# A change to a kernel

A Trainium2 kernel in raw Bass. Each change is traced through the code before it is run; then its result is given, and at the end why.

## The inputs

From the reference program:

~~~python
D_MODEL = 1024
BATCH = 1
SEQ = 256
DEPTH = 1
N_RET_HEADS = 8
RET_HEAD_DIM = D_MODEL // N_RET_HEADS
RET_WIDTH = N_RET_HEADS * RET_HEAD_DIM
RET_CHUNK = 128
ROPE_BASE = 10000.0
CONV_WIDTH = D_MODEL
CONV_GROUPS = 8
CONV_K = 3
FFN_HIDDEN = -(-8 * D_MODEL // (3 * 256)) * 256
EPS = 1e-6
N_MOD = 6
IN_SPLITS = [RET_WIDTH, RET_WIDTH, RET_WIDTH, RET_WIDTH,
             CONV_WIDTH, CONV_WIDTH, CONV_WIDTH,
             D_MODEL, D_MODEL]
IN_COLS = sum(IN_SPLITS)
DEPTH_2 = 2
CHUNK = 64
N_MIXERS = 2
N_RWKV = (DEPTH_2 + 1) // 2
N_MLSTM = DEPTH_2 // 2
NEG = -1e30
RW_HEAD = 64
RW_HEADS = D_MODEL // RW_HEAD
LORA_W = 64
LORA_A = 64
LORA_G = 160
RW_SEGS = (D_MODEL, LORA_W, D_MODEL, D_MODEL, LORA_A, LORA_G)
RW_IN = sum(RW_SEGS)
GN_EPS = 64e-5
ML_HEADS = 8
ML_QK = D_MODEL // 2 // ML_HEADS
ML_V = D_MODEL // ML_HEADS
ML_QKW = 2 * ML_HEADS * ML_QK
ML_VW = ML_HEADS * ML_V
ML_IN = ML_QKW + 2 * ML_VW + 2 * ML_HEADS
CONV_W = 4
GATE_CAP = 15.0
def setup_inputs(seed=0):
    out = dict(first_inputs(seed))
    for name, value in second_inputs(seed + 1).items():
        if name != "x":
            out[name + "_2"] = value
    return out
def setup_inputs(seed=0):
    import zlib
    import numpy as np
    out = dict(_drawn_inputs(seed))
    spreads = {}
    factors = {'ada_b': 3.178,
     'norm_mix_g': 8.0,
     'norm_ffn_g': 64.0,
     'final_norm_g': 2.8,
     'rw_w2_2': 8.0,
     'rw_a0_2': 8.0,
     'rw_k_k_2': 46.748,
     'rw_k_a_2': 23.237,
     'rw_gn_w_2': 31.853,
     'rw_gn_b_2': 64.0,
     'ml_conv_b_2': 8.0,
     'ml_b_i_2': 64.0,
     'ml_hn_w_2': 35.489,
     'ret_w_out': 4.312}
    for name, (base, spread) in spreads.items():
        noise = np.random.default_rng([zlib.crc32(name.encode()), seed]).standard_normal(out[name].shape)
        drawn = base * np.exp(spread * noise) if base else spread * noise
        out[name] = __import__('jax').numpy.asarray(drawn.astype(out[name].dtype))
    for name, factor in factors.items():
        out[name] = (out[name] * factor).astype(out[name].dtype)
    return out
~~~

## The kernel

This version passes the check below. Parts that the changes do not touch are left out, as marked.

~~~python
from contextlib import ExitStack
import concourse.bass as bass
import numpy as np
from concourse import mybir
F32 = mybir.dt.float32
F32R = mybir.dt.float32r
I32 = mybir.dt.int32
ALU = mybir.AluOpType
ACT = mybir.ActivationFunctionType
P = 128
D = 1024
T = 256
NF = D // P
PLANE = NF * T
FFN = 2816
NH = FFN // P
EPS = 1e-6
GN_EPS = 64e-5
KAPPA = float(np.exp(-0.5))
CH = 64
LEVELS = 5
CAP = 15.0
RING = 4
KT = 4
COLS = 512
SLOT = KT * COLS
NPLANES = 15
C_ID, C_ONE, C_BLK, C_MASK, C_LVL = 0, 128, 256, 384, 640
C_CAUS = C_LVL + 128 * (LEVELS + 1)
C_FREQ = C_CAUS + P
C_ZERO = C_FREQ + 2
NCONST = C_ZERO + 64
TWO_PI = (6.28125, 0.0019350051879882812, 3.019916050561733e-07)
VECS = [("c", 8), ("c_2", 8), ("ada_b", 48), ("ada_b_2", 96), ("norm_mix_g", 8), ("norm_ffn_g", 8),
# ... lines 35 to 37 left out
VOFF = {}
# ... lines 39 to 42 left out
NVEC = _n
def shape_constants():
# ... lines 45 to 53 left out
    for lv in range(LEVELS + 1):
        half = 1 << lv
        off = (s // (2 * half) == t // (2 * half)) & (s % (2 * half) < half) & (t % (2 * half) >= half)
        c[:, C_LVL + lv * P:C_LVL + (lv + 1) * P] = off
    c[:, C_CAUS:C_CAUS + P] = s <= t
# ... lines 59 to 66 left out
    for k in range(NF):
        sel[k, k, :] = 1.0
    return c, dec, sel.reshape(NF, NF * P)
def build(nc, d):
    ctx = ExitStack()
    with ctx:
        def sb(name, shape, dt=F32):
            return ctx.enter_context(nc.sbuf_tensor(name, shape, dt))
        sems = {}
        def S(name):
            if name not in sems:
                sems[name] = ctx.enter_context(nc.semaphore(name))
            return sems[name]
        ring = sb("ring", [P, RING, SLOT])
        whi = sb("whi", [P, 2, SLOT], F32R)
        wlo = sb("wlo", [P, 2, SLOT], F32R)
        X = sb("X", [P, NF, T])
        cst = sb("cst", [P, NCONST])
        vec = sb("vec", [P, NVEC])
        mods = sb("mods", [P, 3, 48])
        silu_c = sb("silu_c", [P, 16])
        nscale = sb("nscale", [P, NF])
        gateb = sb("gateb", [NF, 2])
        tiny = sb("tiny", [P, 1])
        adaacc = sb("adaacc", [P, COLS])
        rs = sb("rs", [P, T])
        state = sb("state", [P, NF, P])
        pend = sb("pend", [P, NF, 4])
        parts_r = {}
        for first, n in ((0, 1), (1, 1), (2, 1), (3, 1), (4, 1), (5, 1), (2, 3), (5, 3)):
            with ExitStack() as at_plane:
                if first:
                    at_plane.enter_context(nc.sbuf_tensor(f"below{first}_{n}", [P, first, PLANE], F32))
                parts_r[first, n] = at_plane.enter_context(nc.sbuf_tensor(f"parts{first}_{n}", [P, n, PLANE], F32R))
        arena = sb("arena", [P, NPLANES, PLANE])
        acc = [ctx.enter_context(nc.psum_tensor(f"acc{b}", [P, 1024], F32)) for b in range(2)]
        aux = [ctx.enter_context(nc.psum_tensor(f"aux{b}", [P, 512], F32)) for b in range(4)]
        def pl(i):
            return arena[:, i, :].rearrange("p (f t) -> p f t", t=T)
        def plr(i):
            return parts_r[i, 1][:, 0, :].rearrange("p (f t) -> p f t", t=T)
        def bcast(ap, n):
            return ap.rearrange("p (a t) -> p a t", a=1).to_broadcast([ap.shape[0], n, ap.shape[1]])
        def cc(o, n=P):
            return cst[:, o:o + n]
        def V(name, i=0, n=1, rows=P):
            return vec[0:rows, VOFF[name] + i:VOFF[name] + i + n]
        ident, ones, blk = cc(C_ID), cc(C_ONE), cc(C_BLK)
        block = ctx.enter_context(nc.Block())
        acc_jobs, aux_jobs = {}, {}
        def wait_filled(e, kind, name):
            a, n = (acc_jobs, 2) if kind == "acc" else (aux_jobs, 4)
            a = a[name]
            e.wait_ge(S(f"{kind}_filled{a % n}"), a // n + 1)
            return (acc if kind == "acc" else aux)[a % n]
        def drained(kind, name):
            a, n = (acc_jobs, 2) if kind == "acc" else (aux_jobs, 4)
            return S(f"{kind}_drained{a[name] % n}")
        def wait_drained(e, kind, name):
            a, n = (acc_jobs, 2) if kind == "acc" else (aux_jobs, 4)
            a = a[name]
            e.wait_ge(S(f"{kind}_drained{a % n}"), a // n + 1)
        slots = []
        freed = {}
        split_of, used = [], []
        ada_slots = []
        job_last = {}
        after_job = {}
        def add_slot(kind, dst, srcs):
            slots.append((kind, dst, srcs))
            return len(slots) - 1
        def landed(e, j):
            n = sum(len(slots[i][2]) for i in range(j % RING, j + 1, RING))
            e.wait_ge(S(f"w_landed{j % RING}"), 16 * n)
        def rows_of(w, k0, n, c0, ncols):
            return (P, 0, n, ncols, w[k0 * P:(k0 + n) * P, c0:c0 + ncols].rearrange("(k p) n -> p k n", p=P))
        def ada_group():
            g = len(ada_slots)
            if g < 36:
                w = (d["ada_w"][0], d["ada_w_2"][0], d["ada_w_2"][1])[g // 12]
                ada_slots.append([add_slot("ada", None, [rows_of(w, KT * j, KT, (g % 12) * COLS, COLS)])
                                  for j in range(2)])
        A_IN, B_IN = (0, 1), (2, 3)
        HID_HI, HID_LO = 2, 5
        AR = arena[:, 4:6, :].rearrange("p a n -> p (a n)").rearrange("p (f g r t) -> p f g r t", f=NF, g=2, r=2)
        MM = arena[:, 11:15, :].rearrange("p a n -> p (a n)").rearrange("p (h q) -> p h q", q=512)
        TI = arena[:, 2, :].rearrange("p (h t) -> p h t", t=P)
        TT = arena[:, 3, :].rearrange("p (h t) -> p h t", t=P)
        NM = arena[:, 1, 0:1024].rearrange("p (b n) -> p b n", n=512)
        UU = arena[:, 1, 1024:2048].rearrange("p (b n) -> p b n", n=512)
        BTOK, KTOK = arena[:, 9, 0:1024], arena[:, 9, 1024:2048]
        XSA = arena[:, 2, 0:1024]
        SAT = arena[:, 2, 1024:2048]
        dec = arena[:, 11:13, :].rearrange("p a n -> p (a n)")[:, 0:NF * 384].rearrange("p (h t) -> p h t", t=384)
        cosb, sinb = arena[:, 12, 1024:1280], arena[:, 12, 1280:1536]
        posi = arena[:, 12, 1536:1792].bitcast(I32)
        pbuf = arena[:, 4, 0:768].rearrange("p (b t) -> p b t", t=384)
        lora = state[:, :, :].rearrange("p f v -> p (f v)").rearrange("p (b t) -> p b t", t=T)
        selm = arena[0:NF, 7, 0:1024].rearrange("p (h t) -> p h t", t=P)
        ucol = arena[:, 7, 1024:1040]
        gts = arena[0:NF, 8, 0:2048].rearrange("p (b t) -> p b t", t=T)
        dbuf = arena[:, 9, 0:1920].rearrange("p (b t) -> p b t", t=384)
        ebuf = arena[:, 10, 0:1024].rearrange("p (b t) -> p b t", t=T)
        silug = arena[:, 8, :].rearrange("p (b m t) -> p b m t", b=2, t=T)
        prod = arena[:, 9, :].rearrange("p (b m t) -> p b m t", b=2, t=T)
        def hid(base):
            return parts_r[base, 3][:, :, :].rearrange("p a n -> p (a n)")[:, 0:NH * T].rearrange(
                "p (f t) -> p f t", t=T)
        def tok(plane):
            return arena[:, plane, :].rearrange("p (g n) -> p g n", g=2)
        FW = [512] * 5 + [256]
        def level_steps(lv):
            steps = [("u", 0), ("u", 1), ("v", 0), ("u", 2), ("v", 1), ("t", 0), ("u", 3), ("v", 2), ("t", 1),
                     ("v", 3), ("t", 2), ("t", 3)]
            return [st for st in steps if lv < LEVELS or st[0] != "t"]
        @block.tensor
        def _(pe):
            n_used, n_in = [0], [0]
            def begin(kind, name):
                jobs, n = (acc_jobs, 2) if kind == "acc" else (aux_jobs, 4)
                a = jobs[name] = len(jobs)
                if a >= n:
                    pe.wait_ge(S(f"{kind}_drained{a % n}"), a // n)
                return (acc if kind == "acc" else aux)[a % n], S(f"{kind}_filled{a % n}"), a // n + 1
            def mm(out, lhsT, rhs, start, stop):
                return pe.matmul(out, lhsT, rhs, start=start, stop=stop, skip_group_check=True)
            def ada_reduce(g):
                ps, filled, _ = begin("aux", f"ada{g}")
                pe.wait_ge(S("ada_summed"), g + 1)
                for m in range(4):
                    last = mm(ps[:, m:m + 1], adaacc[:, m * P:(m + 1) * P], ones[:, 0:1], m == 0, True)
                last.then_inc(filled, 1)
            def new_input(n=NF):
                base = n_in[0]
                n_in[0] += n
                return lambda k: pe.wait_ge(S("in_ready"), base + k + 1)
            streamed = []
            def stream(name, w, c0, ncols, nk, x_hi, x_lo, ready=None, tiles=None, srcs=None, reuse=None):
                tiles = tiles or [(m * P, P, m) for m in range(ncols // P)]
                todo = []
                if reuse is not None:
                    todo = [(0, nk, reuse)]
                else:
                    for k0 in range(0, nk, KT if ncols > 256 else 8):
                        n = min(KT if ncols > 256 else 8, nk - k0)
                        src = srcs if srcs else [rows_of(w, k0, n, c0, ncols)]
                        todo.append((k0, n, add_slot("split" if x_lo is not None else "raw", None, src)))
                ps, filled, nth = begin("acc", name)
                for k0, n, j in todo:
                    if x_lo is not None:
                        q = len(split_of)
                        split_of.append(j)
                        pe.wait_ge(S("w_hi"), q + 1)
                        parts = [(whi[:, q % 2, :], (x_hi, x_lo)), (wlo[:, q % 2, :], (x_hi,))]
                    else:
                        landed(pe, j)
                        parts = [(ring[:, j % RING, :], (x_hi,))]
                    for i, (wt, xs) in enumerate(parts):
                        if i == 1:
                            last.then_inc(S("w_hi_used"), 1)
                            pe.wait_ge(S("w_split"), q + 1)
                        for i_m, (off, wd, m) in enumerate(tiles):
                            for k in range(n):
                                if ready and i_m == 0 and i == 0:
                                    ready(k0 + k)
                                rows = P if not srcs or k < len(srcs) - 1 else srcs[-1][0]
                                for x in xs:
                                    o = k * ncols + off
                                    last = mm(ps[0:wd, m * T:(m + 1) * T], wt[0:rows, o:o + wd],
                                              x[0:rows, k0 + k, :],
                                              k0 + k == 0 and i == 0 and x is xs[0] and m % 2 == 0,
                                              k0 + k == nk - 1 and i == len(parts) - 1)
                    if k0 + n < nk:
                        n_used[0] += 1
                        last.then_inc(S("w_used"), 1)
                        end = (S("w_used"), n_used[0])
                    else:
                        last.then_inc(filled, 1)
                        end = (filled, nth)
                    if x_lo is not None:
                        used.append(end)
                    else:
                        freed[j] = end
                job_last[name] = max(j for _, _, j in todo)
                after_job[name] = []
                while len(streamed) < len(ada_slots) and ada_slots[len(streamed)][1] < job_last[name]:
                    g = len(streamed)
                    streamed.append(g)
                    ada_reduce(g)
                    after_job[name].append(g)
                n_jobs[0] += 1
                if n_jobs[0] % 2 == 0 and reuse is None:
                    ada_group()
                return todo[-1][2]
            n_jobs = [0]
            def norm(i):
                ps, filled, _ = begin("aux", f"norm{i}")
                for f in range(NF):
                    pe.wait_ge(S("sq_ready"), NF * i + f + 1)
                    last = mm(ps[:, 0:T], ones, pl(14)[:, f, :], f == 0, f == NF - 1)
                last.then_inc(filled, 1)
            def sums(name, sem, lhsT, plane, j):
                ps, filled, _ = begin("aux", f"{name}{j}")
                pe.wait_ge(S(sem), j + 1)
                mm(ps[:, :], lhsT, arena[:, plane, 512 * j:512 * (j + 1)], True, True).then_inc(filled, 1)
            def to_tokens(name, plane, g, b, waits):
                ps, filled, _ = begin("aux", f"{name}{g}{b}")
                waits()
                for m in range(4):
                    last = pe.matmul(ps[:, m * P:(m + 1) * P], pl(plane)[:, 4 * b + m, g * P:(g + 1) * P], ident,
                                     is_transpose=True, start=m == 0, stop=True, skip_group_check=True)
                last.then_inc(filled, 1)
            def ffn(l, wg, cg, wu, cu, wd):
                x = (plr(0), plr(1))
                r = new_input()
                for c, n in enumerate(FW):
                    stream(f"fg{l}{c}", wg, cg + COLS * c, n, NF, *x, ready=r if c == 0 else None)
                    stream(f"fu{l}{c}", wu, cu + COLS * c, n, NF, *x)
                r = new_input(NH)
                for c in range(2):
                    stream(f"fd{l}{c}", wd, COLS * c, COLS, NH, hid(HID_HI), hid(HID_LO), ready=r if c == 0 else None)
            def pair(name, w, c0, planes, ready=None):
                for c in range(2):
                    stream(f"{name}{c}", w, c0 + COLS * c, COLS, NF, plr(planes[0]), plr(planes[1]),
                           ready=ready if c == 0 else None)
            for g in range(4):
                ada_group()
            pe.wait_ge(S("cst_in"), 16)
            norm(0)
            for g in range(4):
                streamed.append(g)
                ada_reduce(g)
            r = new_input()
            w_in = d["w_in"][0]
            pair("q", w_in, 0, A_IN, r)
            pair("k", w_in, D, A_IN)
            pair("v", w_in, 2 * D, A_IN)
            pair("g", w_in, 3 * D, A_IN)
            for g in range(2):
                for b in range(2):
                    to_tokens("vt", 4, g, b, lambda: wait_drained(pe, "acc", f"v{b}"))
            pair("b", w_in, 4 * D, A_IN)
            def ret_scores(h):
                ps, filled, _ = begin("aux", f"rs{h}")
                pe.wait_ge(S("roped"), 2)
                mm(ps[:, 0:T], pl(3)[:, h, 0:P], pl(2)[:, h, :], True, True)
                mm(ps[:, T:T + P], pl(3)[:, h, P:T], pl(2)[:, h, P:T], False, True).then_inc(filled, 1)
            def weighted(name, h, w, vplane, sem, n, den):
                ps, filled, _ = begin("aux", f"{name}{h}")
                pe.wait_ge(S(sem), n)
                last = mm(ps[:, 0:T], tok(vplane)[:, 0, h * P:(h + 1) * P], w[:, 0:T], True, False)
                last = mm(ps[:, P:T], tok(vplane)[:, 1, h * P:(h + 1) * P], w[:, T:T + P], False, True)
                if den:
                    last = mm(ps[:, T:2 * T], ones, w[:, 0:T], False, False)
                    last = mm(ps[:, T + P:2 * T], ones, w[:, T:T + P], False, True)
                last.then_inc(filled, 1)
            def ret_y(h):
                if h == 0:
                    for g in range(2):
                        for b in range(2):
                            wait_drained(pe, "aux", f"vt{g}{b}")
                weighted("ry", h, pbuf[:, h % 2, :], 5, "ret_w", h + 1, False)
            ret_scores(0)
            ret_scores(1)
            for n, (c0, nm) in enumerate([(5, "c"), (6, "u")]):
                for c in range(2):
                    stream(f"{nm}{c}", w_in, c0 * D + COLS * c, COLS, NF, plr(0), plr(1))
                    h = 2 * (2 * n + c)
                    ret_y(h)
                    ret_y(h + 1)
                    if h + 2 < NF:
                        ret_scores(h + 2)
                        ret_scores(h + 3)
            stream("ga0", w_in, 7 * D, COLS, NF, plr(0), plr(1))
            for h in range(NF):
                wait_drained(pe, "aux", f"ry{h}")
            for j in range(4):
                sums("rmean", "ry_all", ones, 13, j)
            stream("ga1", w_in, 7 * D + COLS, COLS, NF, plr(0), plr(1))
            for j in range(4):
                sums("rvar", "ret_sq", ones, 14, j)
            pair("gb", w_in, 8 * D, A_IN)
            pair("co", d["conv_w_out"][0], 0, B_IN, new_input())
            pair("ro", d["ret_w_out"][0], 0, A_IN, new_input())
            pair("mo", d["mix_w_out"][0], 0, B_IN, new_input())
            norm(1)
            ffn(0, d["ffn_w_gate"][0], 0, d["ffn_w_up"][0], 0, d["ffn_w_down"][0])
            norm(2)
            norm(3)
            w_in = d["rw_w_in_2"][0]
            def small(name, w, c0, ncols, x, ready, tiles):
                stream(name, w, c0, ncols, NF, x, None, ready=ready, tiles=tiles)
            small("wl", w_in, D, 64, pl(0), new_input(), [(0, 64, 0)])
            small("al", w_in, 3 * D + 64, 64, pl(1), new_input(), [(0, 64, 0)])
            four = lambda c: [(c * COLS + m * P, P, m) for m in range(4)]
            for nm, src, w, x in (("w2", "wl", d["rw_w2_2"][0], lora[:, 0:1, :]),
                                  ("a2", "al", d["rw_a2_2"][0], lora[:, 1:2, :]),
# ... lines 364 to 378 left out
                j = stream(nm + "0", w, 0, D, nk, x, None, tiles=four(0), srcs=srcs)
                stream(nm + "1", w, 0, D, nk, x, None, tiles=four(1), srcs=srcs, reuse=j)
            for j in range(4):
                sums("bon", "rk_ready", blk, 11, j)
# ... lines 383 to 388 left out
            for g in range(2):
                gs = slice(g * P, (g + 1) * P)
                for h in range(16):
                    f, i = h // 2, h % 2
                    ps, filled, _ = begin("aux", f"m{g}{h}")
                    if h == 0 and g == 0:
                        pe.wait_ge(S("hats"), 8)
                    mm(ps[:, 0:T], bh[rows[i], f, gs], AR[rows[i], f, g, :, :], True, True)
# ... lines 397 to 427 left out
                for c in range(2):
# ... lines 429 to 431 left out
                    for f in range(NF):
                        mm(yps[:, f * P + 64 * c:f * P + 64 * c + 64], state[:, f, :], AR[:, f, g, 1, cs],
                           f % 4 == 0 and c == 0, False)
                    for b in range(2):
                        ps, filled, _ = begin("aux", f"x{n}{b}")
                        if b == 0 and c == 0:
                            for bb in range(4):
                                wait_drained(pe, "aux", f"v{g}{LEVELS}{bb}")
# ... lines 440 to 457 left out
                    for b in range(2):
                        ps, filled, _ = begin("aux", f"st{n}{b}")
                        wait_drained(pe, "aux", f"sa{n}{b}")
                        if b == 0 and c == 0:
                            for bb in range(2):
                                wait_drained(pe, "aux", f"bt{g}{bb}")
# ... lines 464 to 485 left out
            norm(5)
            w_in = d["ml_w_in_2"][0]
            r = new_input()
            pair("qk", w_in, 0, A_IN, r)
            pe.wait_ge(S("h_whole"), 2 * NF)
            stream("gt", w_in, 3 * D, 16, NF, pl(8), None, tiles=[(0, NF, 0), (NF, NF, 1)])
            pair("mv", w_in, D, A_IN)
            pair("o", w_in, 2 * D, A_IN)
            ps, filled, _ = begin("aux", "ut")
            pe.wait_ge(S("gates"), 2)
            for g in range(2):
                last = pe.matmul(ps[:, NF * g:NF * (g + 1)], gts[:, 3, g * P:(g + 1) * P], cst[0:NF, C_ID:C_ID + NF],
                                 is_transpose=True, start=g == 0, stop=True, skip_group_check=True)
            last.then_inc(filled, 1)
            for g in range(2):
                for b in range(2):
                    to_tokens("mt", 4, g, b, lambda: wait_drained(pe, "acc", f"mv{b}"))
            def ml_num(h):
                if h == 0:
                    for g in range(2):
                        for b in range(2):
                            wait_drained(pe, "aux", f"mt{g}{b}")
                weighted("nd", h, dbuf[:, 3 + h % 2, :], 6, "ml_w", h + 1, True)
            for h in range(NF):
                ps, filled, _ = begin("aux", f"gb{h}")
                mm(ps[:, :], selm[:, h, :], gts[:, 4:6, :].rearrange("p a t -> p (a t)"), True, True)\
                    .then_inc(filled, 1)
                ps, filled, _ = begin("aux", f"ms{h}")
                pe.wait_ge(S("ml_act"), NF)
                rr = rows[h % 2]
                q, k = pl(3)[rr, h // 2, :], pl(3)[rr, 4 + h // 2, :]
                mm(ps[:, 0:T], k[:, 0:P], q, True, True)
                mm(ps[:, T:T + P], k[:, P:T], q[:, P:T], False, True).then_inc(filled, 1)
                if h >= 1:
                    ml_num(h - 1)
            ml_num(NF - 1)
            for j in range(4):
                sums("msq", "ml_sq", ones, 12, j)
            pair("lo", d["ml_w_out_2"][0], 0, A_IN, new_input())
            norm(6)
            ffn(2, gu[1], 0, gu[1], FFN, d["ffn_w_down_2"][1])
            norm(7)
        @block.scalar
        def _(act):
            count = {}
            def do(ins, sig="act_step"):
                count[sig] = count.get(sig, 0) + 1
                last[0] = sig
                ins.then_inc(S(sig), 1)
            last = [None]
            def fence(sig=None):
                act.wait_ge(S(sig or last[0]), count[sig or last[0]])
            f_ = act.activation
            split_at = [0]
            def pump(upto):
                while split_at[0] < len(split_of) and split_of[split_at[0]] <= upto:
                    q = split_at[0]
                    j = split_of[q]
                    _, _, srcs = slots[j]
                    n = sum(s[2] * s[3] for s in srcs)
                    landed(act, j)
                    if q >= 2:
                        act.wait_ge(S("w_hi_used"), q - 1)
                        act.wait_ge(S("w_split"), q - 1)
                    f_(whi[:, q % 2, 0:n], ring[:, j % RING, 0:n], ACT.Copy).then_inc(S("w_hi"), 1)
                    split_at[0] += 1
            def job(name):
                pump(job_last[name] + 2)
            def drain(kind, name, out, in_, func, last=True, **kw):
                ins = f_(out, in_, func, **kw)
                if last:
                    ins.then_inc(drained(kind, name), 1)
                else:
                    do(ins)
            def drain4(name, plane, c, func):
                job(name)
                ps = wait_filled(act, "acc", name)
                drain("acc", name, arena[:, plane, 1024 * c:1024 * (c + 1)], ps[:, :], func)
            def norm(i):
                for f in range(NF):
                    if i == 0:
                        if f == 0:
                            act.wait_ge(S("x_in"), 16)
                    else:
                        act.wait_ge(S("x_ready"), NF * (i - 1) + f + 1)
                    do(f_(pl(14)[:, f, :], X[:, f, :], ACT.Square), "sq_ready")
                do(f_(tiny[:, :], cst[:, C_ONE:C_ONE + 1], ACT.Sqrt))
                ps = wait_filled(act, "aux", f"norm{i}")
                drain("aux", f"norm{i}", rs[:, :], ps[:, 0:T], ACT.Sqrt, scale=1.0 / D, bias=EPS)
            scaled = [0]
            def shift(l, which, val, planes, sig="h_hi"):
                for f in range(NF):
                    act.wait_ge(S("h_scaled"), NF * scaled[0] + f + 1)
                    out = plr(planes[0])[:, f, :] if planes else pl(val)[:, f, :]
                    do(f_(out, pl(val)[:, f, :], ACT.Identity,
                          bias=mods[:, l, 24 * which + f:24 * which + f + 1]), sig)
                scaled[0] += 1
            def head_sqrt(name, plane, scale, eps, j):
                ps = wait_filled(act, "aux", f"{name}{j}")
                drain("aux", f"{name}{j}", arena[:, plane, 512 * j:512 * (j + 1)], ps[:, :], ACT.Sqrt,
                      scale=scale, bias=eps)
            def ffn(l):
                for c, n in enumerate(FW):
                    job(f"fg{l}{c}")
                    ps = wait_filled(act, "acc", f"fg{l}{c}")
                    if c >= 2:
                        act.wait_ge(S("prod_ready"), len(FW) * l + c - 1)
                    drain("acc", f"fg{l}{c}", silug[:, c % 2, 0:n // P, :].rearrange("p m t -> p (m t)"),
                          ps[:, 0:2 * n], ACT.Silu)
                    job(f"fu{l}{c}")
                for c in range(2):
                    job(f"fd{l}{c}")
            act.dma_start(posi, d["positions"].partition_broadcast(P)).then_inc(S("pos_in"), 16)
            act.wait_ge(S("vec_in"), 16)
            do(f_(silu_c[:, :], vec[:, 0:16], ACT.Silu), "c_ready")
            act.wait_ge(S("cst_in"), 16)
            norm(0)
            shift(0, 0, 13, A_IN)
            pump(9)
            act.wait_ge(S("angles"), 2)
            do(f_(sinb, sinb, ACT.Sin), "trig")
            do(f_(cosb, cosb, ACT.Sin), "trig")
            act.dma_start(arena[:, 11:13, :].rearrange("p a n -> p (a n)")[:, 0:NF * 384], d["dec"])\
                .then_inc(S("dec_in"), 16)
            for nm, plane, func in (("q", 2, ACT.Copy), ("k", 3, ACT.Copy), ("v", 4, ACT.Copy), ("g", 6, ACT.Silu),
                                    ("b", 7, ACT.Copy)):
                for c in range(2):
                    drain4(f"{nm}{c}", plane, c, func)
            def tokens(name, g, b, dst):
                ps = wait_filled(act, "aux", f"{name}{g}{b}")
                drain("aux", f"{name}{g}{b}", dst[:, 512 * b:512 * (b + 1)], ps[:, :], ACT.Copy)
            def ret_drain(h):
                ps = wait_filled(act, "aux", f"ry{h}")
                drain("aux", f"ry{h}", pl(13)[:, h, :], ps[:, 0:T], ACT.Copy)
            for n in range(4):
# ... lines 621 to 681 left out
            def turn(name, g, b):
                ps = wait_filled(act, "aux", name)
                drain("aux", name, TI[:, 4 * b:4 * b + 4, :].rearrange("p h t -> p (h t)"), ps[:, :], ACT.Copy)
# ... lines 685 to 772 left out
                        pool.tensor_tensor(NM[:, n % 2, :].rearrange("p (h t) -> p h t", t=P),
                                           MM[:, 4 * b:4 * b + 4, 0:P],
                                           bcast(cc(C_LVL + lv * P), 4), ALU.mult)\
                            .then_inc(S("nm_ready"), 1)
            for h in range(NF):
                pool.wait_ge(S("ml_de"), h + 1)
                diag = dbuf[:, h % 2, :].rearrange("p (b t) -> p b t", t=P)[:, 0:3:2, :]
                pool.tensor_tensor(diag, diag, bcast(cc(C_CAUS), 2), ALU.mult).then_inc(S("ml_mask"), 1)
        @block.vector
        def _(dve):
            count = {}
            def do(ins, sig="dve_step"):
                count[sig] = count.get(sig, 0) + 1
                last[0] = sig
                ins.then_inc(S(sig), 1)
                return count[sig]
            last = [None]
            def fence(sig=None):
                dve.wait_ge(S(sig or last[0]), count[sig or last[0]])
            tt, ts, stt = dve.tensor_tensor, dve.tensor_scalar, dve.scalar_tensor_tensor
            cp = dve.tensor_copy
            at = [0]
            n_split, n_ada = [0], [0]
            def pump(upto):
                while at[0] <= min(upto, len(slots) - 1):
                    j = at[0]
                    kind, _, srcs = slots[j]
                    if kind == "split":
                        q = n_split[0]
                        n = sum(s[2] * s[3] for s in srcs)
                        dve.wait_ge(S("w_hi"), q + 1)
                        if q >= 2:
                            dve.wait_ge(*used[q - 2])
                        tt(wlo[:, q % 2, 0:n], ring[:, j % RING, 0:n], whi[:, q % 2, 0:n].bitcast(F32),
                           ALU.subtract).then_inc(S("w_split"), 1)
                        freed[j] = (S("w_split"), q + 1)
                        n_split[0] += 1
                    elif kind == "ada":
                        g, half = n_ada[0] // 2, n_ada[0] % 2
                        cs = silu_c[:, (0 if g < 12 else 8) + KT * half:][:, 0:KT]
                        if g == 0 and half == 0:
                            dve.wait_ge(S("c_ready"), 1)
                        landed(dve, j)
                        if half == 0 and g >= 1:
                            wait_filled(dve, "aux", f"ada{g - 1}")
                        for k in range(KT):
                            w = ring[:, j % RING, k * COLS:(k + 1) * COLS]
                            if half == 0 and k == 0:
                                last_ada[0] = (S("dve_step"), do(ts(adaacc[:, :], w, cs[:, 0:1], None, ALU.mult)))
                                continue
                            dve.wait_ge(*last_ada[0])
                            sig = "dve_step" if k < KT - 1 else ("ada_half", "ada_summed")[half]
                            n = do(stt(out=adaacc[:, :], in0=w, scalar=cs[:, k:k + 1], in1=adaacc[:, :],
                                       op0=ALU.mult, op1=ALU.add), sig)
                            last_ada[0] = (S(sig), n)
                        freed[j] = last_ada[0]
                        n_ada[0] += 1
                    at[0] += 1
            last_ada = [None]
            def ada_finish(g):
                ps = wait_filled(dve, "aux", f"ada{g}")
                l, c = g // 12, 4 * (g % 12)
                b = V("ada_b", c, 4) if l == 0 else V("ada_b_2", 48 * (l - 1) + c, 4)
                tt(mods[:, l, c:c + 4], ps[:, 0:4], b, ALU.add).then_inc(drained("aux", f"ada{g}"), 1)
                ada_done[0] = g
            ada_done = [-1]
            def job(name):
                pump(job_last[name] + 2)
            def done(name):
                for g in after_job[name]:
                    ada_finish(g)
            def mod(l, i, f=0, n=1):
                g = 12 * l + (8 * i + f + n - 1) // 4
                assert g <= ada_done[0], (l, i, g, ada_done[0])
                return mods[:, l, 8 * i + f:8 * i + f + n]
            def mods_ready(l, i):
                g = 12 * l + (8 * i + 7) // 4
                assert g <= ada_done[0]
                wait_drained(dve, "aux", f"ada{g}")
            def to_input(planes, val, f, nhid=None, sig="in_ready"):
                hi, lo = planes
                n = do(cp(hi, val))
                dve.wait_ge(S("dve_step"), n)
                do(tt(lo, val, hi.bitcast(F32), ALU.subtract), sig)
            def plane_input(planes, plane, fs=range(NF)):
                hi, lo, val = plr(planes[0]), plr(planes[1]), pl(plane)
                n = do(cp(hi[:, fs[0], :], val[:, fs[0], :]))
                for f in fs:
                    m = n
                    if f != fs[-1]:
                        n = do(cp(hi[:, f + 1, :], val[:, f + 1, :]))
                    dve.wait_ge(S("dve_step"), m)
                    do(tt(lo[:, f, :], val[:, f, :], hi[:, f, :].bitcast(F32), ALU.subtract), "in_ready")
                fence()
            def norm_scale(i):
                wait_drained(dve, "aux", f"norm{i}")
                do(dve.reciprocal(rs[:, :], rs[:, :]))
                fence()
            def norm_mod(i, l, which, gain, val, planes, sig="in_ready"):
                mods_ready(l, 3 * which + 1)
                sc, sh = mod(l, 3 * which + 1, 0, NF), 3 * which
                if gain:
                    do(stt(out=nscale[:, :], in0=sc, scalar=1.0, in1=V(gain, 0, NF), op0=ALU.add, op1=ALU.mult))
                else:
                    do(ts(nscale[:, :], sc, 1.0, None, ALU.add))
                norm_scale(i)
                def low(f):
                    dve.wait_ge(S("h_hi"), norm_mods[0] * NF + f + 1)
                    do(stt(out=plr(planes[1])[:, f, :], in0=pl(val)[:, f, :], scalar=mod(l, sh, f),
                           in1=plr(planes[0])[:, f, :].bitcast(F32), op0=ALU.add, op1=ALU.subtract), "in_ready")
                for f in range(NF):
                    do(stt(out=pl(val)[:, f, :], in0=X[:, f, :], scalar=nscale[:, f:f + 1], in1=rs[:, :],
                           op0=ALU.mult, op1=ALU.mult), "h_scaled")
                    if planes and f >= 2:
                        low(f - 2)
                if planes:
                    low(NF - 2)
                    low(NF - 1)
                    norm_mods[0] += 1
            norm_mods = [0]
            def head_center(name, plane, n, sig):
                for j in range(4):
                    ps = wait_filled(dve, "aux", f"{name}mean{j}")
                    y = arena[:, plane, 512 * j:512 * (j + 1)]
                    stt(out=y, in0=ps[:, :], scalar=-1.0 / n, in1=y, op0=ALU.mult, op1=ALU.add)\
                        .then_inc(drained("aux", f"{name}mean{j}"), 1)
            def head_scale(name, plane, sqp):
                for j in range(4):
                    sl = slice(512 * j, 512 * (j + 1))
                    wait_drained(dve, "aux", f"{name}{j}")
                    do(dve.reciprocal(arena[:, sqp, sl], arena[:, sqp, sl]))
                    fence()
                    do(tt(arena[:, plane, sl], arena[:, plane, sl], arena[:, sqp, sl], ALU.mult))
            def update_x(name, l, i):
                for c in range(2):
                    job(f"{name}{c}")
                    ps = wait_filled(dve, "acc", f"{name}{c}")
                    for m in range(4):
                        f = 4 * c + m
                        do(stt(out=X[:, f, :], in0=ps[:, m * T:(m + 1) * T], scalar=mod(l, i, f), in1=X[:, f, :],
                               op0=ALU.mult, op1=ALU.add), "x_ready")
                    dve_drained(f"{name}{c}")
                    done(f"{name}{c}")
            def dve_drained(name):
                dve.wait_ge(S("x_ready"), count["x_ready"])
                dve.sem_inc(drained("acc", name), 1)
# ... lines 919 to 938 left out
            def skip(names):
                for n in names:
                    job(n)
                    done(n)
            pump(7)
            for g in range(4):
                ada_finish(g)
            norm_mod(0, 0, 0, "norm_mix_g", 13, A_IN)
            pump(9)
            dve.wait_ge(S("pos_in"), 16)
            dve.wait_ge(S("cst_in"), 16)
# ... lines 950 to 974 left out
            def rope(plane, nm):
                for c in range(2):
                    wait_drained(dve, "acc", f"{nm}{c}")
                t, tmp = pl(plane), pl(14)
                for a, b in ((slice(0, 64), slice(64, 128)), (slice(64, 128), slice(0, 64))):
                    do(tt(tmp[a, :, :], t[b, :, :], bcast(sinb[b, :], NF), ALU.mult))
                fence()
                do(tt(t, t, bcast(cosb, NF), ALU.mult))
                fence()
                do(tt(t, t, tmp, ALU.add), "roped")
                fence("roped")
# ... lines 986 to 995 left out
            def ret_weights(h):
                ps = wait_filled(dve, "aux", f"rs{h}")
                if h >= 2:
                    wait_filled(dve, "aux", f"ry{h - 2}")
                tt(pbuf[:, h % 2, :], ps[:, 0:384], dec[:, h, :], ALU.mult).then_inc(drained("aux", f"rs{h}"), 1)
                wait_drained(dve, "aux", f"rs{h}")
                dve.sem_inc(S("ret_w"), 1)
# ... lines 1003 to 1084 left out
            def mixed(i, plane, sig="in_ready"):
                for f in range(NF):
                    do(stt(out=pl(plane)[:, f, :], in0=xx[:, f, :], scalar=V("rw_mix_2", 8 * i + f), in1=hf[:, f, :],
                           op0=ALU.mult, op1=ALU.add), sig)
# ... lines 1089 to 1259 left out
            G = lambda i: gts[:, i, :]
# ... lines 1261 to 1333 left out
        def _(sp):
            sp.dma_start(vec[:, :], d["vec"]).then_inc(S("vec_in"), 16)
            for j, (kind, _, srcs) in enumerate(slots):
                if j == 1:
                    sp.dma_start(X[:, :, :], d["x"]).then_inc(S("x_in"), 16)
# ... lines 1339 to 1348 left out
_VEC_NAMES = [n for n, _ in VECS]
_BIG = ["positions", "ada_w", "w_in", "ret_w_out", "conv_w_out", "mix_w_out", "ffn_w_gate", "ffn_w_up", "ffn_w_down",
        "ada_w_2", "rw_w_in_2", "rw_w2_2", "rw_a2_2", "rw_g2_2", "rw_w_out_2", "ml_w_in_2", "ml_b_i_2", "ml_b_f_2",
        "ml_w_out_2", "ffn_w_gu_2", "ffn_w_down_2"]
def kernel(**inputs):
# ... lines 1354 to 1362 left out
    for n, a in arrays.items():
        d[n] = nc.dram_tensor(f"in_{n}", a.shape, mybir.dt.from_np(a.dtype), kind="ExternalInput").ap()
    d["out"] = nc.dram_tensor("out_y", (P, NF, T), F32, kind="ExternalOutput").ap()
    build(nc, d)
    r = run_bass_kernel_spmd(nc, [{f"in_{n}": a for n, a in arrays.items()}], core_ids=[0])
    y = r.results[0]["out_y"]
    return np.ascontiguousarray(y.transpose(2, 1, 0)).reshape(1, T, D)
~~~

## The check

Each version is built for the chip and then run in the instruction-level simulator with its race detector on. The run must end, and the outputs must be finite and agree with the reference within bounds. A version can fail by a data race, a semaphore race, a deadlock, NaN or inf, wrong values, a read of memory that it has not written, or a refusal by the build. The simulator fills memory that was never written with NaN and refuses most reads of bytes that still belong to an earlier tile.

## Change 1, to the kernel above

~~~diff
--- before.py
+++ after.py
@@ -140,12 +140,14 @@
             e.wait_ge(S(f"w_landed{j % RING}"), 16 * n)
         def rows_of(w, k0, n, c0, ncols):
             return (P, 0, n, ncols, w[k0 * P:(k0 + n) * P, c0:c0 + ncols].rearrange("(k p) n -> p k n", p=P))
-        def ada_group():
-            g = len(ada_slots)
+        def ada_half():
+            g, half = len(ada_slots) // 2, len(ada_slots) % 2
             if g < 36:
                 w = (d["ada_w"][0], d["ada_w_2"][0], d["ada_w_2"][1])[g // 12]
-                ada_slots.append([add_slot("ada", None, [rows_of(w, KT * j, KT, (g % 12) * COLS, COLS)])
-                                  for j in range(2)])
+                ada_slots.append(add_slot("ada", None, [rows_of(w, KT * half, KT, (g % 12) * COLS, COLS)]))
+        def two_ahead(name):
+            after = [j for j in split_of if j > job_last[name]]
+            return after[1] if len(after) > 1 else len(slots) - 1
         A_IN, B_IN = (0, 1), (2, 3)
         HID_HI, HID_LO = 2, 5
         AR = arena[:, 4:6, :].rearrange("p a n -> p (a n)").rearrange("p (f g r t) -> p f g r t", f=NF, g=2, r=2)
@@ -212,6 +214,13 @@
                         src = srcs if srcs else [rows_of(w, k0, n, c0, ncols)]
                         todo.append((k0, n, add_slot("split" if x_lo is not None else "raw", None, src)))
                 ps, filled, nth = begin("acc", name)
+                after_job[name] = []
+                def reduce_ready(before):
+                    while 2 * len(streamed) + 1 < len(ada_slots) and ada_slots[2 * len(streamed) + 1] < before:
+                        g = len(streamed)
+                        streamed.append(g)
+                        ada_reduce(g)
+                        after_job[name].append(g)
                 for k0, n, j in todo:
                     if x_lo is not None:
                         q = len(split_of)
@@ -224,6 +233,7 @@
                     for i, (wt, xs) in enumerate(parts):
                         if i == 1:
                             last.then_inc(S("w_hi_used"), 1)
+                            reduce_ready(j)
                             pe.wait_ge(S("w_split"), q + 1)
                         for i_m, (off, wd, m) in enumerate(tiles):
                             for k in range(n):
@@ -248,17 +258,10 @@
                     else:
                         freed[j] = end
                 job_last[name] = max(j for _, _, j in todo)
-                after_job[name] = []
-                while len(streamed) < len(ada_slots) and ada_slots[len(streamed)][1] < job_last[name]:
-                    g = len(streamed)
-                    streamed.append(g)
-                    ada_reduce(g)
-                    after_job[name].append(g)
-                n_jobs[0] += 1
-                if n_jobs[0] % 2 == 0 and reuse is None:
-                    ada_group()
+                reduce_ready(job_last[name])
+                if reuse is None:
+                    ada_half()
                 return todo[-1][2]
-            n_jobs = [0]
             def norm(i):
                 ps, filled, _ = begin("aux", f"norm{i}")
                 for f in range(NF):
@@ -289,8 +292,8 @@
                 for c in range(2):
                     stream(f"{name}{c}", w, c0 + COLS * c, COLS, NF, plr(planes[0]), plr(planes[1]),
                            ready=ready if c == 0 else None)
-            for g in range(4):
-                ada_group()
+            for half in range(8):
+                ada_half()
             pe.wait_ge(S("cst_in"), 16)
             norm(0)
             for g in range(4):
@@ -550,7 +553,7 @@
                     f_(whi[:, q % 2, 0:n], ring[:, j % RING, 0:n], ACT.Copy).then_inc(S("w_hi"), 1)
                     split_at[0] += 1
             def job(name):
-                pump(job_last[name] + 2)
+                pump(two_ahead(name))
             def drain(kind, name, out, in_, func, last=True, **kw):
                 ins = f_(out, in_, func, **kw)
                 if last:
@@ -837,7 +840,7 @@
                 ada_done[0] = g
             ada_done = [-1]
             def job(name):
-                pump(job_last[name] + 2)
+                pump(two_ahead(name))
             def done(name):
                 for g in after_job[name]:
                     ada_finish(g)
~~~

### Trace

1. The hunks, in order.
 - `ada_group` becomes `ada_half`: one ring slot per call, and `ada_slots` becomes a flat list of slot numbers. `two_ahead(name)` is new and indexes `split_of`.
 - `stream` gains `reduce_ready`, called inside the job at `i == 1` and once at its end. It touches aux banks, `ada_summed` and `after_job`.
 - The end of `stream` adds one half per non-reuse job, where the old code added two slots every second job. `n_jobs` goes.
 - The prologue calls `ada_half` eight times.
 - Both `job` functions (ScalarE and VectorE) pump to `two_ahead(name)`, no longer to `job_last[name] + 2`.

2. Prologue. Eight calls give `g, half` = (0,0), (0,1), ... (3,1), in slots 0 to 7. The row block is `KT * half`, the same as the old `KT * j`. VectorE's `g, half = n_ada[0] // 2, n_ada[0] % 2` matches, and `pump(7)` still covers four groups. After `for g in range(4)`, `streamed` has length 4, so the first candidate in `reduce_ready` is `ada_slots[9]`. These agree.

3. First jobs. q0 takes slots 8 and 9, then ada 10 (group 4, half 0). q1 takes 11 and 12, then ada 13 (group 4, half 1). k0 takes 14 and 15, then ada 16 (group 5, half 0). In k0 at slot 14, `i == 1`, `ada_slots[9]` = 13 < 14, so group 4 is reduced there. Could the PE wait on `ada_summed` >= 5 while VectorE waits on the PE? VectorE takes slot 13 before slot 14. For slot 13 it needs only the landing and its own steps. Slot 13's DMA reuses slot 9's ring place, which VectorE frees through `w_split`. No cycle there.

4. VectorE at slot 16, half 0, runs `wait_filled(dve, "aux", f"ada{g - 1}")`, that is ada4. The PE issues that reduction inside k0 before the `w_split` wait of slot 14. `two_ahead("k0")` is the second split after 15, slot 18, so VectorE reaches slot 16 in its pump for k0 at the latest. With ordinary split jobs on both sides this wait is met by the job in progress, given that its aux bank has been drained.

5. Are the modulation groups early enough for the asserts in `mod`? Jobs before norm(1): q, k, v, g, b give 10; c and u give 4; ga, gb give 4; co, ro, mo give 6; together 24. That is 8 + 24 = 32 halves, 16 groups, while layer 0 needs groups up to 11. The supply is ample at that point. A move within a stream also keeps a reduction's place among aux jobs, as no other aux job lies inside a stream.

6. Now the numbers of ffn 0. The 24 jobs take three slots each: slots 8 to 79. In the ffn, `FW` has five widths of 512 and one of 256. Ten jobs take 2 + 1 slots and two take 1 + 1 slots: 34 slots, 80 to 113. fd00 has NH = 22 k-tiles, six slots, 114 to 119, with ada 120. fd01 has 121 to 126, with ada 127. The job total is 38, so the half in slot 127 has index 8 + 37 = 45: group 22, half 1.

7. After ffn 0 the PE traces `norm(2)`, `norm(3)`, then `small("wl", ...)` and `small("al", ...)`. `small` passes `x_lo` = None, so these slots have kind "raw" and do not enter `split_of`. With ncols 64 each takes one slot: wl 128, ada 129 (group 23, half 0), al 130, ada 131 (group 23, half 1). The next slot is 132 or later, and so is the first split after fd01. Lines 364 to 378 are left out, but any split job there comes after al in trace order.

8. What does `two_ahead("fd01")` return? `after` holds the splits above 126, and they all lie at 132 or beyond; later split jobs exist (the ml ones for certain), so `after[1]` >= 133. The old bound was 128. So the pump now reaches across both raw jobs.

9. ScalarE. Its `ffn` ends with `job(f"fd{l}{c}")`, printed. For fd01, `pump` takes every split up to `after[1]`, the first at some j >= 132. It runs `landed(act, j)`, which needs the DMA into ring place j % 4. The weight queue walks `slots` in order, so slot 132 must be loaded by then, and it reuses place 0 of slot 128 (wl). Slot 128 is freed by `freed[j] = end`, here `(filled, nth)` of acc job wl. The loop body that consumes `freed` is left out, but without that wait wl's weights would be overwritten unread.

10. Can the PE finish wl first? wl has `ready` = `new_input()`, and before it the PE runs `norm(2)` with `pe.wait_ge(S("sq_ready"), NF * i + f + 1)`, at i = 2 from 17 to 24. Those increments come from ScalarE's `norm(2)`. It must read X after fd01's update (`x_ready`), and ScalarE's queue is strict FIFO. ScalarE stands in the pump of fd01, ahead of that norm. Cycle: ScalarE waits for split >= 132 to land, the load waits for wl, wl waits behind norm(2), norm(2) waits for ScalarE.

11. Does VectorE have a way round, or a block of its own? `update_x` calls `job(f"{name}{c}")` before `wait_filled(dve, "acc", ...)` and the X updates. Its ffn body is left out, so that fd0 goes through `update_x` is read from the names. If it does, the pump for fd01 handles ada 127 (group 22, half 1), skips raw 128, and meets ada 129, half 0: it waits for ada22 to be filled.

12. Where is ada22 reduced? Its second half is slot 127. In fd01, `reduce_ready(job_last[name])` tests 127 < 126, false. The next stream is wl. It has one part, so the `i == 1` call never runs; the final call tests 127 < 128 and reduces group 22 after wl's matmuls. Could an earlier increment meet that wait? `wait_filled` asks for `a // n + 1` on the bank of exactly that aux job, so no earlier job reaches the value.

13. wl's matmuls need inputs that derive from X after the fd01 update. VectorE makes that update after `job("fd01")`. This is a second cycle: VectorE waits for ada22, ada22 waits for wl, wl waits for VectorE. It needs no ring argument and no left-out SP line.

14. Was this shape absent before? The old bound for fd01 was `job_last + 2`, which stopped before any split behind the raw jobs, and a group's half 0 waited only on a group reduced by an earlier stream. So the passing version does not contradict the finding.

15. Remaining places, briefly. `two_ahead` near the end returns `len(slots) - 1`, and fewer than two splits are left there. Ada halves stop at `g < 36`. No buffer grows and no operand changes, so space and operand rules are untouched.

16. Weighing. No build check is seen to trip before the run. The look-ahead past wl and al is fixed by slot numbers, not by timing, and it blocks ScalarE and most likely VectorE too. Layer 0 runs until its last ffn job, and no output is written by then. The forecast is that the kernel stops with the engines waiting on each other at the end of ffn 0.

Verdict before the run: it deadlocks (chance of passing: 4 in 100).

### Result

The version deadlocked.

~~~text
DeadlockException: Deadlock detected!
simulate(): machine quiescent with 43 timeline(s) still parked — deadlock:
  core 0 I-11834: parked on SemWait { wait: SyncWait { sync_type: semaphore, id: 124, ant_name: Some("w_landed0"), wait_mode: sem_ge_imm, wait_value: Some(560), wait_reg: None }, receive_overhead_ns: 4 }
  core 0 I-12845: parked on SemWait { wait: SyncWait { sync_type: semaphore, id: 165, ant_name: Some("mm_ready"), wait_mode: sem_ge_imm, wait_value: Some(4), wait_reg: None }, receive_overhead_ns: 35 }
  core 0 I-14103: parked on SemWait { wait: SyncWait { sync_type: semaphore, id: 105, ant_name: Some("aux_filled2"), wait_mode: sem_ge_imm, wait_value: Some(14), wait_reg: None }, receive_overhead_ns: 7 }
  core 0 I-16150: parked on SemWait { wait: SyncWait { sync_type: semaphore, id: 108, ant_name: Some("acc_filled0"), wait_mode: sem_ge_imm, wait_value: Some(20), wait_reg: None }, receive_overhead_ns: 0 }
  core 0 I-4491: parked on SemWait { wait: SyncWait { sync_type: semaphore, id: 102, ant_name: Some("sq_ready"), wait_mode: sem_ge_imm, wait_value: Some(17), wait_reg: None }, receive_overhead_ns: 29 }
[cut]
~~~

## Trying a fix

Steps 8 to 13 found it. `aux_filled2` >= 14 is aux job 54, `ada22` (step 12); `w_landed0` >= 560 is 35 loads, slot 136 if sources are single; `acc_filled0` >= 20 is acc job 38, wl; `sq_ready` >= 17 is PE's `norm(2)`. The look-ahead must end before the next raw slot.

~~~diff
--- before.py
+++ after.py
@@ -147,6 +147,8 @@
                 ada_slots.append(add_slot("ada", None, [rows_of(w, KT * half, KT, (g % 12) * COLS, COLS)]))
         def two_ahead(name):
-            after = [j for j in split_of if j > job_last[name]]
-            return after[1] if len(after) > 1 else len(slots) - 1
+            raws = [j for j in range(job_last[name] + 1, len(slots)) if slots[j][0] == "raw"]
+            stop = raws[0] if raws else len(slots)
+            after = [j for j in split_of if job_last[name] < j < stop]
+            return after[1] if len(after) > 1 else stop - 1
         A_IN, B_IN = (0, 1), (2, 3)
         HID_HI, HID_LO = 2, 5
~~~

For fd01 the bound becomes 127, so ScalarE reaches `norm(2)` and VectorE updates X before slot 129 asks for `ada22`. The same bound covers al and gt, and both engines use it. The remaining risk is in left-out lines: VectorE now waits at ada halves behind raw jobs, such as the one after w20, until that job's final reduction. If such a `job` call precedes the job's inputs, or a `done` call is missing, another deadlock shows. A pass is more likely. Chance of passing: 77 in 100.

The patched version passed the check.

The run confirms that a bound ending before the next raw slot lets both engines past fd01; it was not run on a chip. The try's "must end before the next raw slot" is stricter than needed: at fd01, VectorE passes over raw slot 128 without a wait, and slot 129 is the first that blocks it. The patch cures the fault and keeps the half per non-reuse job. It gives up the split look-ahead across raw slots. The fallback `stop - 1` was not tested alone. The forecast's remarks on w20 and on `job` and `done` calls guessed at left-out lines.

## Why change 1 failed

A look-ahead may take in a slot only if nothing it waits for depends on work that the pumping engine issues later. The rule comes from the code, with the in-order engine queues of the Trainium skill. Before the change, the fixed `+ 2` ended fd01's pump at the two ada halves behind it, short of any raw slot. The skill's page on hangs lists unsatisfiable semaphore waits as a cause, so a chip would hang too (not run).

The trace in hindsight. The forecast before the change's run was right. Steps 8 to 10 decided it for ScalarE, and steps 12 and 13 found VectorE's cycle.

Step 14 is false where it says "a group's half 0 waited only on a group reduced by an earlier stream". In the first kernel fg05 and fu05 have one slot each, so fg05's `+ 2` bound reaches group 21's half 0. That half waits on ada20, which is reduced at the end of fg05's own stream. That VectorE calls `job` for fg05 is inferred, since its ffn is left out.

Two smaller slips do not change the outcome. Step 8 gives the old bound as 128, which is the old formula applied to the new slot numbers; in the first kernel fd01 ends at slot 125, so its bound was 127. Step 12 says that fd01's last `reduce_ready` tests 127 < 126; `ada_half` runs only after that call, so slot 127 is not yet in `ada_slots` and the length test 45 < 45 already ends the loop.

Steps 7 and 9 rested on left-out slot and weight-queue lines, and step 11 on a guess about VectorE's ffn. The parked waits on `acc_filled0` and `aux_filled2` support the last two. The patched version passed with only the bound changed, so the halves added after raw jobs did not have to go.

To carry over. When a prefetch bound changes from a slot count to a count of one slot kind, compute it at the stretch where other kinds sit between. Check that no slot inside the bound needs work which the pumping engine issues only later.
